# A change to a kernel

A Trainium2 kernel in Tile. Each change is traced through the code before it is run; then its result is given, and at the end why.

## The inputs

From the reference program:

~~~python
D_MODEL = 1024
BATCH = 1
SEQ = 1024
DEPTH = 2
PLE_DIM = 256
N_EVEN = (DEPTH + 1) // 2
N_ODD = DEPTH // 2
SSD_HEADS = 16
SSD_HEAD_DIM = 64
SSD_INNER = SSD_HEADS * SSD_HEAD_DIM
SSD_GROUPS = 2
SSD_HPG = SSD_HEADS // SSD_GROUPS
SSD_STATE = 128
SSD_CONV = 4
SSD_CHUNK = 128
SSD_XBC = SSD_INNER + 2 * SSD_GROUPS * SSD_STATE
SC_DIM = 1024
SC_CONV = 3
MIX_IN = SSD_INNER + SSD_XBC + SSD_HEADS + 3 * SC_DIM
MIX_OUT = SSD_INNER + SC_DIM
ATTN_HEADS = 16
ATTN_KV_HEADS = 4
ATTN_GROUP = ATTN_HEADS // ATTN_KV_HEADS
ATTN_HEAD_DIM = 64
WINDOW = 128
ATTN_BLOCK = 128
QKV_DIM = (ATTN_HEADS + 2 * ATTN_KV_HEADS) * ATTN_HEAD_DIM
D_FF = ((8 * D_MODEL + 3 * 256 - 1) // (3 * 256)) * 256
ALPHA = (2 * DEPTH) ** 0.25
BETA = (8 * DEPTH) ** -0.25
LN_EPS = 1e-5
RMS_EPS = 1e-5
kernel_name = 'hybrid_ssd_shortconv_swa_deepnorm'
~~~

The reference program's inputs, by name, type and shape:

~~~text
x: float32 [1, 1024, 1024]
p: float32 [2, 1, 1024, 256]
w_in_mix: float32 [1, 1024, 5648]
ssd_conv_w: float32 [1, 4, 1536]
ssd_conv_b: float32 [1, 1536]
ssd_dt_bias: float32 [1, 16]
ssd_a_log: float32 [1, 16]
ssd_d: float32 [1, 16]
ssd_norm_w: float32 [1, 1024]
sc_conv_w: float32 [1, 3, 1024]
w_out_mix: float32 [1, 2048, 1024]
w_qkv: float32 [1, 1024, 1536]
b_qkv: float32 [1, 1536]
attn_sinks: float32 [1, 16]
w_o: float32 [1, 1024, 1024]
b_o: float32 [1, 1024]
ln_mix_g: float32 [2, 1024]
ln_mix_b: float32 [2, 1024]
w_ffn_gate: float32 [2, 1024, 2816]
w_ffn_up: float32 [2, 1024, 2816]
w_ffn_down: float32 [2, 2816, 1024]
ln_ffn_g: float32 [2, 1024]
ln_ffn_b: float32 [2, 1024]
w_ple: float32 [2, 256, 1024]
w_ple_gate: float32 [2, 1024, 1024]
b_ple_gate: float32 [2, 1024]
~~~

## The kernel

This version passes the check below. Parts that the changes do not touch are left out, as marked.

~~~python
from contextlib import ExitStack
import concourse.bass as bass
import concourse.tile as tile
from concourse import mybir
from concourse._compat import with_exitstack
F32 = mybir.dt.float32
F32R = mybir.dt.float32r
AF = mybir.ActivationFunctionType
ALU = mybir.AluOpType
AX = mybir.AxisListType
PSUM = bass.MemoryType.PSUM
P = 128
NT = 1024
HB = 512
# ... lines 15 to 21 stand in the diff
EPS = 1e-5
NEG = -1.0e30
_VEC = [("conv_w", 48), ("conv_b", 12), ("ssd_d", 8), ("norm_w", 8), ("sc_w", 24), ("b_q", 8), ("b_k", 2), ("b_o", 8),
        ("ln_mix_g", 16), ("ln_mix_b", 16), ("ln_ffn_g", 16), ("ln_ffn_b", 16), ("b_ple", 16)]
VC = {}
_n = 0
for _name, _k in _VEC:
    VC[_name] = _n
    _n += _k
NVEC = _n
# ... lines 32 to 34 left out
def trunk(ctx: ExitStack, tc: tile.TileContext, xT, pT, w_in, w_dt, w_out, w_q, w_k, w_v, w_o, w_gate, w_up, w_down,
          w_pg, w_p, vecs, rows, consts, sel, out, dbg=None):
    nc = tc.nc
    V = nc.vector
    G = nc.gpsimd
    A = nc.scalar
    T = nc.tensor
    cpool = ctx.enter_context(tc.tile_pool(name="cpool", bufs=1))
    xpool = ctx.enter_context(tc.tile_pool(name="xpool", bufs=16))
    wpool = ctx.enter_context(tc.tile_pool(name="wpool", bufs=3))
    spool = ctx.enter_context(tc.tile_pool(name="spool", bufs=2))
    room = {}
    def open_rooms(*names):
        for n in names:
            c = ExitStack()
            kw = {"space": PSUM} if n.startswith("ps") else {"side": "right"}
            room[n] = c, c.enter_context(tc.tile_pool(name="room_" + n, bufs=8 if n == "r" else 1, reuse_waits="tile", **kw))
    def close_rooms(*names):
        for n in names:
            room.pop(n)[0].close()
    def pool(stack, name, bufs=1, side=None):
        return stack.enter_context(tc.tile_pool(name=name, bufs=bufs, side=side, reuse_waits="tile"))
    def bank(tag, name):
        if "ps8" in room:
            return room["ps8"][1].tile([P, HB], F32, tag="ps", name=name, bufs=8)
        return room["ps"][1].tile([P, HB], F32, tag=tag, name=name, bufs={"g": 2, "c": 1, "a": 3, "b": 2}[tag])
    gtags, gcount = ["g", "g", "c"], [0]
    cst = cpool.tile([P, 640], F32, name="cst")
    ident, tri, mask, ones = cst[:, 0:128], cst[:, 128:256], cst[:, 256:512], cst[:, 512:640]
    vec = cpool.tile([P, NVEC], F32, name="vec")
    row = cpool.tile([P, NROW], F32, name="row")
    mean = cpool.tile([P, P], F32, name="mean")
# ... lines 67 to 73 stand in the diff
    def hs(H):
        return slice(H * HB, (H + 1) * HB)
    def f4(pool, name, tag="f"):
        return (pool or room["r"][1]).tile([P, NT], F32, tag=tag, name=name)
    open_rooms("r", "ps")
    def x4(name, pool=None, tag="x"):
        return (pool or xpool).tile([P, 2, HB], F32R, tag=tag, name=name)
    def gps(name="g"):
        gcount[0] += 1
        return bank(gtags[gcount[0] % len(gtags)], name)
    def split(X, src, lo_eng=None):
        A.copy(X[:, 0, :], src)
        (lo_eng or V).tensor_sub(X[:, 1, :], src, X[:, 0, :].bitcast(F32))
    count = [0]
    wpools = [wpool]
    lo_eng = [V, G]
    def unit(ap, parts=1, at=None):
        k = count[0]
        count[0] += 1
        with tc.high_priority() if k >= 5 else ExitStack():
            st = spool.tile([P, KT, P], F32, tag="st", name="st")
            if at is None:
                wpools.append(wpools.pop(0))
            W = (at or wpools[-1]).tile([P, 2, KT, P], F32R, tag="w", name="W")
            for i in range(parts):
                ks = slice(i * KT // parts, (i + 1) * KT // parts)
                nc.sync.dma_start(st[:, ks], ap[:, ks])
                A.copy(W[:, 0, ks], st[:, ks])
                lo_eng[k % len(lo_eng)].tensor_sub(W[:, 1, ks], st[:, ks], W[:, 0, ks].bitcast(F32))
        return W
    def mm3(ps, W, i, X, first, last):
        T.matmul(ps, W[:, 0, i, :], X[:, 0, :], start=first, stop=False)
        T.matmul(ps, W[:, 0, i, :], X[:, 1, :], start=False, stop=False)
        T.matmul(ps, W[:, 1, i, :], X[:, 0, :], start=False, stop=last)
    def col(W, X, H, ps=None):
        ps = ps or gps()
        for i in range(KT):
            mm3(ps, W, i, X[i][H], i == 0, i == KT - 1)
        return ps
    def stt(out, in0, scalar, in1, op0, op1, eng=None):
        return (eng or V).scalar_tensor_tensor(out=out, in0=in0, scalar=scalar, in1=in1, op0=op0, op1=op1)
    def lag_order(n, lag):
        seq = []
        for i in range(n + lag):
            if i < n:
                seq.append((i, 0))
            if i >= lag:
                seq.append((i - lag, 1))
        return seq
    def dump(name, aps):
        if dbg is not None and name in dbg:
            for i, a in enumerate(aps):
                nc.sync.dma_start(dbg[name][i], a)
    class Norm:
        def __init__(self, pool, r, dst, g, b, base, X, new=None, centered=False):
            self.new, self.centered = new, centered
            self.pool, self.r, self.dst, self.g, self.b, self.base, self.X = pool, r, dst, g, b, base, X
# ... lines 131 to 137 stand in the diff
                sq = self.pool.tile([P, HB], F32, tag="lnt", name="lnt", bufs=2)
                A.activation(sq, rm, AF.Square)
                V.tensor_add(self.q[H], self.q[H], sq)
        def add(self, H, m):
            r, h = self.r, hs(H)
            if self.centered:
                return self.square(H, m)
            if m == 0:
                self.s[H] = self.pool.tile([P, HB], F32, tag="lns", name="lns", bufs=2)
            elif m == 1:
                V.tensor_add(self.s[H], r[0][:, h], r[1][:, h])
            elif m <= 3:
                V.tensor_add(self.s[H], self.s[H], r[m][:, h])
            if m == 3:
                sr = self.pool.tile([P, HB], F32R, tag="lnt", name="lnr", bufs=2)
                A.copy(sr, self.s[H])
                pp = bank("b", "lnp")
                T.matmul(pp, mean_r, sr, start=True, stop=True)
                self.piv[H] = pp
                stt(self.s[H], pp, -4.0, self.s[H], ALU.mult, ALU.add)
                for j in range(4):
                    V.tensor_sub(r[j][:, h], r[j][:, h], pp)
                    self.square(H, j)
            elif m > 3:
                V.tensor_sub(r[m][:, h], r[m][:, h], self.piv[H])
                self.square(H, m)
                V.tensor_add(self.s[H], self.s[H], r[m][:, h])
        def finish(self, H):
            r, h, X, dst = self.r, hs(H), self.X, self.dst
            rs = bank("a", "lnw")
            if self.centered:
                T.matmul(rs, mean, self.q[H], start=True, stop=True)
                sd = self.q[H]
                A.activation(sd, rs, AF.Sqrt, bias=eps)
                V.reciprocal(out=rs, in_=sd)
                return self.scale(H, rs)
            dl = bank("a", "lnd")
            T.matmul(dl, mean, self.s[H], start=True, stop=True)
            T.matmul(rs, mean, self.q[H], start=True, stop=True)
            d2 = self.pool.tile([P, HB], F32, tag="lnt", name="lnt", bufs=2)
            A.activation(d2, dl, AF.Square)
            sd = self.q[H]
            V.tensor_tensor(out=sd, in0=rs, in1=d2, op=ALU.subtract)
            A.activation(sd, sd, AF.Sqrt, bias=eps)
            for j in range(KT):
                V.tensor_sub(r[j][:, h], r[j][:, h], dl)
                if j == 3:
                    V.reciprocal(out=rs, in_=sd)
            self.scale(H, rs)
        def scale(self, H, rs):
            r, h, X, dst = self.r, hs(H), self.X, self.dst
            for j in range(KT):
                if dst[j] is None:
                    dst[j] = f4(None, f"r{j}")
                stt(r[j][:, h], r[j][:, h], vcol(self.g, self.base + j), rs, ALU.mult, ALU.mult)
                A.activation(dst[j][:, h], r[j][:, h], AF.Identity, bias=vcol(self.b, self.base + j))
                X[j][H] = self.new(j, H) if self.new else x4(f"x{j}{H}")
                split(X[j][H], dst[j][:, h], G if j % 2 == 0 else V)
    B11, B21, B22, T1, T3, T4, T2 = range(7)
    NPAIR = NFF // 2 - 1
    def ffn_half(w, H, X, sg, hC):
        wg, wu, f = w
        pg = col(wg, X, H)
        with tc.high_priority():
            A.activation(sg, pg, AF.Silu)
        pu = col(wu, X, H)
        with tc.high_priority():
            V.tensor_tensor(out=sg, in0=sg, in1=pu, op=ALU.mult)
            nc.sync.dma_start(hC[H, f], sg)
    def ffn_first(layer, X, tp, norm, extra):
        hC = tc.dram_tile([2, 2, P, HB], F32, name=f"hC{layer}")
        wpools[:] = [wpool]
        w = [(unit(w_gate[layer, 0]), unit(w_up[layer, 0]), 0),
             (unit(w_gate[layer, 1]), unit(w_up[layer, 1], at=extra[0]), 1)]
# ... lines 212 to 216 left out
    def ffn(layer, first, X, r, X2):
        w01, hC, (wq, cq) = first
        hT = tc.dram_tile([7, NPAIR, P, HB], F32, name=f"hT{layer}")
        xs = tc.dram_tile([KT, P, NT], F32, name=f"xs{layer}")
        xc = tc.dram_tile([KT, P, NT], F32, name=f"xc{layer}")
# ... lines 222 to 225 left out
        def two(pl, name, tag="T"):
            return pl.tile([P, 2, 2, HB], F32R, tag=tag, name=name)
# ... lines 228 to 236 left out
        for k in range(4):
# ... lines 238 to 243 left out
            for src, pl, to, eng in ((b, tb, Tb, V), (a, ta, Ta, G)):
# ... lines 245 to 250 left out
                t = two(pl, f"T{k}")
                sv = src.rearrange("p (b n) -> p b n", b=2)
                A.copy(t[:, :, 0, :], sv)
                eng.tensor_sub(t[:, :, 1, :], sv, t[:, :, 0, :].bitcast(F32))
                to.append((t[:, 0], t[:, 1]))
        Bv = {B11: [X[k][0] for k in range(4)], B21: [X[4 + k][0] for k in range(4)], B22: [X[4 + k][1] for k in range(4)],
              T1: [t[0] for t in Ta], T3: [t[1] for t in Ta], T4: [t[0] for t in Tb], T2: [t[1] for t in Tb]}
        def cast_sub(W, src, eng=None):
            A.copy(W[:, 0], src)
            (eng or V).tensor_sub(W[:, 1], src, W[:, 0].bitcast(F32))
        def weights(ap0, ap1):
            with tc.high_priority():
                a = spool.tile([P, KT, P], F32, tag="st", name="st")
                nc.sync.dma_start(a, ap0)
                b = spool.tile([P, KT, P], F32, tag="st", name="st")
                nc.sync.dma_start(b, ap1)
                def w8(name):
                    return wpool.tile([P, 2, KT, P], F32R, tag="w", name=name)
                lo, hi = slice(0, 4), slice(4, 8)
                wA = w8("wA")
# ... lines 271 to 276 left out
                wS = w8("wS")
# ... lines 278 to 280 left out
                wV = w8("wV")
                cast_sub(wV, b)
            return {B11: (wA, 0), B21: (wA, 4), T2: (wS, 0), B22: (wS, 4), T1: (wU, 0), T3: (wV, 0), T4: (wV, 4)}
        def prod(ps, Ws, which, first):
            W, o = Ws[which]
            for k in range(4):
                x = Bv[which][k]
                for j, (l, xl) in enumerate(((0, 0), (0, 1), (1, 0))):
                    T.matmul(ps, W[:, l, o + k, :], x[:, xl, :], start=first and k == 0 and j == 0, stop=k == 3 and j == 2,
                             skip_group_check=True)
        def seven(Ws, kind):
            c1_, c2_ = f4(None, "c1"), f4(None, "c2")
            h0, h1 = slice(0, HB), slice(HB, NT)
            def hp(f, *a, **k):
                with tc.high_priority():
                    f(*a, **k)
            x, y, z = bank("a", "px"), bank("a", "py"), bank("a", "pz")
            prod(x, Ws, B11, True)
            hp(A.copy, c1_[:, h0], x)
            prod(y, Ws, B21, True)
            hp(V.tensor_add, c1_[:, h0], c1_[:, h0], y)
            prod(x, Ws, T2, False)
            hp(A.copy, c1_[:, h1], x)
            prod(z, Ws, T1, True)
            hp(A.copy, c2_[:, h1], z)
            prod(x, Ws, T3, False)
            hp(V.tensor_add, c2_[:, h1], c2_[:, h1], x)
            if kind == "swap":
                prod(x, Ws, T4, False)
                prod(z, Ws, B22, False)
            else:
                prod(z, Ws, B22, False)
            hp(V.tensor_add, c1_[:, h1], c1_[:, h1], z)
            if kind != "swap":
                prod(x, Ws, T4, False)
            return c1_, c2_, x
        def load_t(src):
            t = f4(xpool, "tf", "x").rearrange("p (b n) -> p b n", b=2)
            nc.gpsimd.dma_start(t, src.rearrange("b p n -> p b n"))
            return t
        xsum = wq.tile([P, 2, NT], F32, tag="w", name="xsum")
        def token_steps():
            acc, new = xsum[:, 0], xsum[:, 1]
            nc.gpsimd.dma_start(acc, xs[0])
            for k in range(1, KT):
# ... lines 326 to 331 stand in the diff
                A.copy(acc[:, hs(H)], pm)
# ... lines 333 to 339 stand in the diff
            f = 2 * q + 2
            h0, h1 = slice(0, HB), slice(HB, NT)
            g1, g2, px = seven(weights(w_gate[layer, f], w_gate[layer, f + 1]), "")
            with tc.high_priority():
                A.activation(g1, g1, AF.Silu)
                A.activation(g2[:, h1], g2[:, h1], AF.Silu)
                A.activation(g2[:, h0], px, AF.Silu)
            if q:
# ... lines 348 to 354 stand in the diff
            V.tensor_tensor(out=u1, in0=u1, in1=g1, op=ALU.mult)
            def keep(t, at, n=2):
                nc.sync.dma_start(hT[at:at + n, q].rearrange("b p n -> p b n"), t.rearrange("p (b n) -> p b n", n=HB))
            keep(u2, B21)
            keep(u1[:, h0], B11, 1)
            next(token, None)
            n1, n2 = f4(xpool, "n1", "x"), f4(xpool, "n2", "x")
            V.tensor_sub(n1[:, h0], u1[:, h1], u1[:, h0])
            V.tensor_sub(n1[:, h1], u2[:, h1], u1[:, h1])
            V.tensor_sub(n2[:, h1], u2[:, h1], n1[:, h0])
            V.tensor_sub(n2[:, h0], u2[:, h0], n2[:, h1])
            keep(n1, T1)
            keep(n2, T4)
        c1.close()
        cq.close()
# ... lines 370 to 389 stand in the diff
                A.copy(t[:, :, 0], st)
                V.tensor_sub(t[:, :, 1], st, t[:, :, 0].bitcast(F32))
            return t
# ... lines 393 to 427 stand in the diff
                    st = spool.tile([P, KT, P], F32, tag="st", name="st")
                    for i in range(2):
                        src = w_down[layer, 2 * (q0 + 2 * kp + i) + 2 + j].rearrange("p (m e) c -> p m e c", e=2)[:, :, 0, :]
                        nc.sync.dma_start(st[:, 4 * i:4 * i + 4], src)
                    return w8(st, "wd", kp, (B11, B21)[j])
            raws, s1s = [], []
            def raw_load():
                with tc.high_priority() if ch else ExitStack():
# ... lines 436 to 452 stand in the diff
                if which == T2:
                    s1s.append(xpool.tile([P, 2, 4, P], F32, tag="x", name="s1"))
                    V.tensor_add(s1s[kp], a21, a22)
                    V.tensor_sub(a21, a11, a21)
                    V.tensor_sub(a11, s1s[kp], a11)
                    return a11
                if which == B22:
                    V.tensor_sub(a12, a12, a11)
                return {T1: s1s[kp], T3: a21, B22: a12, T4: a22}[which]
# ... lines 462 to 527 stand in the diff
            self.pool, self.tag = pool, tag
# ... lines 529 to 553 stand in the diff
            for H in range(2):
                pw = bank("a", "pw")
                hi, lo = Wp[m // 4]
                for i in range(2):
                    k = 2 * (m % 4) + i
                    T.matmul(pw, hi[:, k, :], PX[i][H][:, 0, :], start=i == 0, stop=False)
                    T.matmul(pw, hi[:, k, :], PX[i][H][:, 1, :], start=False, stop=False)
                    T.matmul(pw, lo[:, k, :], PX[i][H][:, 0, :], start=False, stop=i == 1)
                A.copy(t[:, hs(H)], pw)
            nc.gpsimd.dma_start(pws[layer, m].rearrange("h p n -> p h n"), t.rearrange("p (h n) -> p h n", h=2))
    def ple(layer, r, X, tp, norm, newX, spill):
        W = {}
        def pieces(m):
            with tc.high_priority():
                st = spool.tile([P, KT, P], F32, tag="st", name="st")
                nc.sync.dma_start(st, w_pg[layer, m])
                hi, lo = [xpool.tile([P, KT, P], F32R, tag="x", name=n) for n in ("wh", "wl")]
# ... lines 571 to 584 stand in the diff
            sg = tp.tile([P, HB], F32, tag="ft", name="sgm", bufs=2)
            n = HB // 2 if newX is None and (m, H) == (MT - 1, 1) else HB
            for c in range(0, HB, n):
                rc = r[m][:, H * HB + c:H * HB + c + n]
                for i in range(KT):
                    for j, (l, xl) in enumerate(((0, 0), (0, 1), (1, 0))):
                        T.matmul(ps[:, c:c + n], W[m][l][:, i, :], X[i][H][:, xl, c:c + n], start=i == j == 0,
                                 stop=i == KT - 1 and j == 2)
                with tc.high_priority():
                    A.activation(sg[:, c:c + n], ps[:, c:c + n], AF.Sigmoid, bias=vcol("b_ple", layer * 8 + m))
                    V.tensor_tensor(out=sg[:, c:c + n], in0=sg[:, c:c + n], in1=pw[:, c:c + n], op=ALU.mult)
                    V.tensor_add(rc, rc, sg[:, c:c + n])
                nc.gpsimd.dma_start(spill[m, :, H * HB + c:H * HB + c + n], rc)
            if newX is not None:
                newX[m][H] = x4(f"x{m}{H}")
                split(newX[m][H], r[m][:, hs(H)])
    def ffn_ple(layer, first, X, r, spill, more):
        X2, X3 = empty(), empty() if more else None
        close_rooms("ps")
        open_rooms("ps8")
        rr, c2, lnp, norm = ffn(layer, first, X, r, X2)
        ple(layer, rr, X2, lnp, norm, X3, spill)
        dump(f"x3_{layer}", rr)
        c2.close()
        wpools[:] = [wpool]
        lo_eng[:] = [V, G]
        close_rooms("ps8")
        open_rooms(*(["r", "ps"] if more else []))
        return X3
    def residual(ra, m, pl, src):
        ra[m] = f4(pl, f"ra{m}")
        nc.sync.dma_start(ra[m], src)
    def out_proj(Ws, X, r, norm, lag, scale=1.0, then=None):
        W = {}
        for m, H in lag_order(MT, lag):
            if H == 0:
                for i in range(3) if m == 0 else [m + 2] if m + 2 < MT else []:
                    W[i] = unit(Ws(i))
                if then is not None:
                    then(m)
            ps = col(W[m], X, H)
            with tc.high_priority():
                if scale == 1.0:
                    V.tensor_tensor(out=r[m][:, hs(H)], in0=r[m][:, hs(H)], in1=ps, op=ALU.add)
                else:
                    stt(r[m][:, hs(H)], r[m][:, hs(H)], scale, ps, ALU.mult, ALU.add)
            if norm is not None:
                if H == 0:
                    norm.add(0, m)
                elif m >= 2:
                    norm.add(1, m - 2)
                if (m, H) == (MT - 1, 0):
                    norm.finish(0)
        if norm is not None:
            norm.add(1, MT - 2)
            norm.add(1, MT - 1)
    def empty():
        return [[None, None] for _ in range(KT)]
    X = empty()
    xf = [f4(None, f"xf{j}") for j in range(KT)]
    early = []
    for H in range(2):
        for j in range(KT):
            nc.sync.dma_start(xf[j][:, hs(H)], xT[j].rearrange("p a b -> p (a b)")[:, hs(H)])
            if H == 0 and j in (0, 2):
                early.append(unit(w_in[8 + j // 2], 2 - j // 2))
            X[j][H] = x4(f"x{j}{H}")
            split(X[j][H], xf[j][:, hs(H)], V)
        if H == 0:
            nc.sync.dma_start(vec, vecs)
    YS = [None] * 8
    ysc = [None] * 8
    with ExitStack() as mctx:
        tcm = pool(mctx, "tcm")
        def t2(name):
            return tcm.tile([P, HB], F32, tag="t2", name=name, bufs=3)
        sctx = ExitStack()
        prectx = ExitStack()
# ... lines 663 to 666 left out
        V.tensor_scalar_mul(out=cwh, in0=vec[:, VC["conv_w"]:VC["conv_w"] + 60], scalar1=0.5)
# ... lines 668 to 670 left out
        def steps():
# ... lines 672 to 678 left out
            A.copy(Wdt[:, :, 0:16], wst)
            G.tensor_sub(Wdt[:, :, 16:32], wst, Wdt[:, :, 0:16].bitcast(F32))
            sst = f4(prep, "pre").rearrange("p (a b) -> p a b", b=P)
            nc.sync.dma_start(sst[:48], sel)
            A.copy(SEL[:48], sst[:48])
            dtT = [ts.tile([32, HB], F32, name="dtT", tag="h", bufs=3) for _ in range(2)]
# ... lines 685 to 743 left out
        def xbc_tiles(ns, Ws=None):
# ... lines 745 to 747 left out
            for H, n, W, pre, o in [(H, *a) for H in range(2) for a in zip(ns, Ws, pres, os)]:
                ps = col(W, X, H)
                A.copy(pre[:, hs(H)], ps)
                acc = o[:, hs(H)]
# ... lines 752 to 759 left out
        def ssd(g):
# ... lines 761 to 763 left out
            for Q in range(4):
# ... lines 765 to 767 left out
                for ci in range(2):
# ... lines 769 to 771 left out
                    tp = bank("b", "xst")
# ... lines 773 to 781 left out
                    if c < NCH - 1:
                        xw = ts.tile([P, HB], F32, tag="xw", name="xw")
                        V.tensor_tensor(out=xw.rearrange("p (h d) -> p h d", d=64), in0=v, in1=hb(dx), op=ALU.mult)
                        bp2 = bank("b", "bt")
                        T.transpose(bp2[:, 0:P], Bt_[:, cs], ident)
                        Btok = ts.tile([P, P], F32, tag="btok", name="btok", bufs=2)
                        A.copy(Btok, bp2[:, 0:P])
                        sp = bank("b", "st")
                        T.matmul(sp, Btok, xw, start=True, stop=True)
                        hn = ts.tile([P, HB], F32, tag="h", name="h", bufs=3)
                        if hprev is None:
                            A.copy(hn, sp)
                        else:
                            V.tensor_tensor(out=hn.rearrange("p (h d) -> p h d", d=64),
                                            in0=hprev.rearrange("p (h d) -> p h d", d=64), in1=hb(cd), op=ALU.mult)
                            V.tensor_tensor(out=hn, in0=hn, in1=sp, op=ALU.add)
                        hprev = hn
                qs = slice(Q * 256, (Q + 1) * 256)
                for p in range(4):
                    j = 4 * g + p
                    gp = bank("a", "seg")
# ... lines 803 to 806 left out
                    M = ts.tile([P, HB], F32, tag="m", name="m", bufs=3)
                    for k in range(2):
                        for ci in range(2):
                            a = (2 * Q + ci) * 16 + 8 * g + 2 * p + k
                            o = slice(k * 256 + ci * P, k * 256 + (ci + 1) * P)
                            V.tensor_scalar(out=M[:, o], in0=gp[:, o], scalar1=acs[:, a:a + 1], scalar2=0.0,
                                            op0=ALU.subtract, op1=ALU.min)
                    A.activation(M, M, AF.Exp)
                    V.tensor_tensor(out=M.rearrange("p (k q) -> p k q", k=2), in0=M.rearrange("p (k q) -> p k q", k=2),
                                    in1=cbm.rearrange("p c l -> p (c l)").unsqueeze(1).broadcast_to([P, 2, 256]), op=ALU.mult)
                    yd = bank("a", "yd")
# ... lines 818 to 821 left out
                    yo = bank("a", "yo")
                    lo = P if Q == 0 else 0
                    for ci in range(2):
                        if hin[ci] is not None:
# ... lines 826 to 831 left out
                    stt(y, y, vcol("ssd_d", j), yd[:, 0:256], ALU.mult, ALU.add)
                    V.tensor_tensor(out=e2[:, lo:], in0=e2[:, lo:], in1=yo[:, lo:256], op=ALU.mult)
                    V.tensor_add(y[:, lo:], y[:, lo:], e2[:, lo:])
        def group(g):
            if g == 0:
                YS[0:2] = xbc_tiles((0, 1), early)
# ... lines 838 to 843 left out
        lo_eng[:] = [G]
# ... lines 845 to 847 left out
        cctx = ExitStack()
        def centres():
            cp = pool(cctx, "cen", bufs=2, side="right")
            units = [(l, f) for l in range(2) for f in range(NFF)]
            ts_ = {}
            for i in range(len(units) + 1):
                if i < len(units):
                    l, f = units[i]
                    ts_[i] = cp.tile([P, KT, P], F32, tag="c", name="dc")
                    nc.gpsimd.dma_start(ts_[i], w_down[l, f])
                if i >= 1:
# ... lines 859 to 864 stand in the diff
            if j == 2:
                sctx.close()
                ysp = pool(mctx, "ysp", bufs=6)
            Wc, Wh, Wb = unit(w_in[28 + j]), unit(w_in[36 + j]), unit(w_in[20 + j])
            pre = f4(prep, "spre")
            o = f4(bcp[0] if j < 2 else ysp, f"ysc{j}")
            ysc[j] = o
            for H in range(2):
                pc = col(Wc, X, H)
                t = t2("c")
                A.copy(t, pc)
# ... lines 876 to 880 left out
                V.tensor_tensor(out=pre[:, hs(H)], in0=t, in1=ph, op=ALU.mult)
                acc = o[:, hs(H)]
                A.activation(acc, pre[:, hs(H)], AF.Copy, scale=vcol("sc_w", j * 3 + 2))
                for s in (1, 2):
                    lo, hi = max(H * HB, s), (H + 1) * HB
                    stt(o[:, lo:hi], pre[:, lo - s:hi - s], vcol("sc_w", j * 3 + 2 - s), o[:, lo:hi], ALU.mult, ALU.add)
                pb = col(Wb, X, H)
                V.tensor_tensor(out=acc, in0=acc, in1=pb, op=ALU.mult)
# ... lines 889 to 891 left out
        lo_eng[:] = [V, G]
        for _ in cs:
# ... lines 894 to 896 left out
        rctx = ExitStack()
# ... lines 898 to 905 left out
        def rms(g, q):
            for H in range(2):
                vp = bank("b", "rms")
                T.matmul(vp, ones, q[H], start=True, stop=True)
                A.activation(q[H], vp, AF.Sqrt, bias=eps, scale=1.0 / 512.0)
                V.reciprocal(out=q[H], in_=q[H])
                for jj in range(4):
                    m = 4 * g + jj
                    y = YS[m][:, hs(H)]
                    stt(y, y, vcol("norm_w", m), q[H], ALU.mult, ALU.mult)
        for g in range(2):
            q = [tcm.tile([P, HB], F32, tag="rq", name="rq", bufs=2) for _ in range(2)]
            for jj in range(4):
                m = 4 * g + jj
                W = unit(w_in[m])
# ... lines 921 to 925 left out
                for H in range(2):
                    th = t2("zt")
                    A.activation(th, zps[H], AF.Tanh, scale=0.5)
                    stt(th, th, 1.0, zps[H], ALU.add, ALU.mult)
                    y = YS[m][:, hs(H)]
                    stt(y, th, 0.5, y, ALU.mult, ALU.mult)
# ... lines 932 to 953 left out
        for H in range(2):
# ... lines 955 to 957 left out
    X = empty()
    norm = Norm(Tp, ra, r, "ln_mix_g", "ln_mix_b", 0, X)
    out_proj(lambda m: w_out[m, 0], XY, ra, norm, LAG)
    first = ffn_first(0, X, Tp, norm, extra)
# ... lines 962 to 964 left out
    X = ffn_ple(0, first, X, r, xmid, True)
    def attend(m, t, jj, q, kh, kl, vt, o, ta):
# ... lines 967 to 987 left out
        V.tensor_tensor(out=es, in0=sk, in1=nm, op=ALU.subtract)
        V.tensor_scalar_mul(out=nm, in0=nm, scalar1=-1.0)
# ... lines 990 to 994 left out
        V.tensor_tensor(out=den, in0=den, in1=es, op=ALU.add)
        V.reciprocal(out=den, in_=den)
# ... lines 997 to 1000 left out
        for hd in range(2):
            tp = bank("b", "pt")
# ... lines 1003 to 1016 left out
    with ExitStack() as actx:
# ... lines 1018 to 1022 left out
        for t in range(2):
            W = unit(w_k[t])
# ... lines 1025 to 1039 left out
        for b in range(8):
            ps = gps("v")
            H, o = b // 4, (b % 4) * P
            for i in range(KT):
                wv = Wv[i // 4].rearrange("p l (k n) m -> p l k (n m)", n=2)
                xh, xl = X[i][H][:, 0, o:o + P], X[i][H][:, 1, o:o + P]
# ... lines 1046 to 1051 left out
        for m in range(MT):
            t = m // 4
            W = unit(w_q[m])
# ... lines 1055 to 1078 left out
    X = empty()
# ... lines 1080 to 1083 left out
    norm = Norm(Tp, ra, r, "ln_mix_g", "ln_mix_b", 8, X)
    out_proj(lambda m: w_o[m], XO, ra, norm, LAG, then=reload)
    first = ffn_first(1, X, Tp, norm, extra)
# ... lines 1087 to 1150 left out
def build(d, dbg_names=()):
# ... lines 1152 to 1154 left out
    for name in _ARGS:
        arrays[f"in_{name}"] = d[name]
        args.append(nc.dram_tensor(f"in_{name}", d[name].shape, F32, kind="ExternalInput").ap())
    args.append(nc.dram_tensor("out_0_dram", (KT, P, NT), F32, kind="ExternalOutput").ap())
    dbg = {n: nc.dram_tensor("dbg_" + n, (KT, P, NT), F32, kind="ExternalOutput").ap() for n in dbg_names}
# ... lines 1160 to 1169 left out
~~~

## The check

Each version is built for the chip and then run in the instruction-level simulator with its race detector on. The run must end, and the outputs must be finite and agree with the reference within bounds. A version can fail by a data race, a semaphore race, a deadlock, NaN or inf, wrong values, a read of memory that it has not written, or a refusal by the build. The simulator fills memory that was never written with NaN and refuses most reads of bytes that still belong to an earlier tile. Tile gives a tile its slot at its first write; tiles of one tag take their slots in the order in which the code first writes them, while other ready work may be reordered; a deadlock over slots is found when the kernel is built. The race detector takes semaphore waits and drains, with what follows from them, as order. Queue order serves between TensorE's matmuls and transposes, except in the row-tile case below; on another engine it does not order a compute instruction's write after an earlier compute instruction's read, whatever the distance. It also counts as data races, when nothing orders them, two engines on one PSUM bank and 32-partition quadrant, reads included; two matmuls from different row tiles of one tiling mode into one bank and quadrant; and two Pool instructions in which different Q7 cores both read or both write the same 16 partitions, the cores being counted from each operand's start partition. A wait on an engine's compute instruction covers its earlier compute instructions. Most reads of SBUF or PSUM bytes last written under another tensor's name are refused, padding included.

## Change 1, to the kernel above

~~~diff
--- before.py
+++ after.py
@@ -15,7 +15,7 @@
 KT = 8
 MT = 8
 LAG = 4
-PLAG = 6
+PLAG = 4
 NFF = 22
 NCH = 8
 ALPHA = 4.0 ** 0.25
@@ -67,7 +67,7 @@
     mean_r = cpool.tile([P, P], F32R, name="mean_r")
     eps = cpool.tile([P, 1], F32, name="eps")
     V.memset(eps, EPS)
-    cen = vec[:, 0:2 * NFF].rearrange("p (l n) -> p l n", l=2)
+    cen = vec[:, 0:64].rearrange("p (l n) -> p l n", l=2)
     def vcol(name, i):
         c = VC[name] + i
         return vec[:, c:c + 1]
@@ -131,7 +131,7 @@
             self.s, self.piv, self.q = {}, {}, {}
         def square(self, H, m):
             rm = self.r[m][:, hs(H)]
-            if m == 0:
+            if H not in self.q:
                 self.q[H] = self.pool.tile([P, HB], F32, tag="lnq", name="lnq", bufs=2)
                 A.activation(self.q[H], rm, AF.Square)
             else:
@@ -326,6 +326,7 @@
                 nc.gpsimd.dma_start(new, xs[k])
                 yield
                 G.tensor_add(acc, acc, new)
+            yield
             for H in range(2):
                 pm = bank("a", "xm")
                 T.matmul(pm, mean, acc[:, hs(H)], start=True, stop=True)
@@ -333,7 +334,7 @@
             for k in range(KT):
                 nc.gpsimd.dma_start(new, xs[k])
                 yield
-                V.tensor_sub(new, new, acc)
+                G.tensor_sub(new, new, acc)
                 nc.gpsimd.dma_start(xc[k], new)
         token = token_steps()
         for q in range(NPAIR):
@@ -348,7 +349,8 @@
                 next(token, None)
             u1, u2, px = seven(weights(w_up[layer, f], w_up[layer, f + 1]), "")
             if q == NPAIR - 1:
-                early = [[load_t(hT[w, i:i + 2]) for i in (0, 2)] for w in (B11, B21)]
+                hh = [load_t(hC[H]) for H in range(2)]
+                early = [load_t(hT[B11, i:i + 2]) for i in (0, 2)]
             with tc.high_priority():
                 V.tensor_tensor(out=u2[:, h0], in0=g2[:, h0], in1=px, op=ALU.mult)
             V.tensor_tensor(out=u2[:, h1], in0=u2[:, h1], in1=g2[:, h1], op=ALU.mult)
@@ -370,20 +372,19 @@
         close_rooms("r")
         c2 = ExitStack()
         fe = pool(c2, "fe")
-        wraw = pool(c2, "wraw", bufs=4)
+        wraw = pool(c2, "wraw", bufs=6)
         ft = pool(c2, "ft")
         lnp = pool(c2, "lnp", side="right")
-        chunks = [(0, 4), (4, 4), (8, 2)]
+        chunks = [(0, 6), (6, 4)]
         rr = [f4(ft if m == KT - 1 else xpool, f"rr{m}", "rl" if m == KT - 1 else "x") for m in range(KT)]
-        def residuals(ms, rx):
-            for m in ms:
-                t = rx.pop(0)
-                stt(rr[m], t, ALPHA, rr[m], ALU.mult, ALU.add)
-        turn = [0]
-        def t8(name):
-            i = turn[0] % 6
-            turn[0] += 1
-            return (fe if i < 2 else ft).tile([P, 2, 2, HB], F32R, tag="t", name=name, bufs=2 if i < 2 else 4)
+        places = [fe, fe, ft, ft]
+        def t8(name, pl=None):
+            if pl is None:
+                pl = places[0]
+                places.append(places.pop(0))
+            return pl.tile([P, 2, 2, HB], F32R, tag="t", name=name, bufs=2)
+        def wr(name, dtype=F32R):
+            return wraw.tile([P, 2, KT, P], dtype, tag="wr", name=name)
         def split_t(st):
             t = t8("tt")
             with tc.high_priority():
@@ -393,35 +394,58 @@
         x8 = {}
         def new(j, H):
             if j % 2 == 0:
-                x8[H] = wraw.tile([P, 2, 2, HB], F32R, tag="wr", name=f"x{j}{H}") if H == 1 and j >= 4 else t8(f"x{j}{H}")
+                if (j >= 4) == (H == 0):
+                    x8[H] = t8(f"x{j}{H}", (ft, fe)[H])
+                else:
+                    x8[H] = wr(f"x{j}{H}").rearrange("p a (b c) m -> p (a b c m)", b=2).rearrange("p (k l n) -> p k l n", k=2, l=2)
             return x8[H][:, j % 2]
         norm = Norm(lnp, rr, rr, "ln_ffn_g", "ln_ffn_b", 8 * layer, X2, new, True)
         touched = set()
-        def add(m, H, ps):
+        def add(m, H, ps, last=False):
             o = rr[m][:, hs(H)]
             with tc.high_priority():
                 if (m, H) in touched:
                     V.tensor_tensor(out=o, in0=o, in1=ps, op=ALU.add)
                 else:
                     A.copy(o, ps)
+                if last:
+                    norm.add(H, m)
             touched.add((m, H))
+        def centred(W, src, c):
+            A.activation(W[0], src, AF.Identity, bias=c)
+            stt(W[1], src, c, W[0].bitcast(F32), ALU.add, ALU.subtract)
+        Wd = []
+        for i in range(2):
+            with tc.high_priority():
+                st = spool.tile([P, KT, P], F32, tag="st", name="st")
+                nc.sync.dma_start(st, w_down[layer, i])
+                W = wpool.tile([P, 2, KT, P], F32R, tag="w", name="W")
+                centred((W[:, 0], W[:, 1]), st, cen[:, layer, i:i + 1])
+            Wd.append(W)
+        hh = [split_t(t) for t in hh]
+        for H in range(2):
+            for m in range(MT):
+                ps = bank("a", "dn")
+                for i in range(2):
+                    mm3(ps, Wd[i], m, hh[H][:, i], i == 0, i == 1)
+                add(m, H, ps)
+        reads = {B11: (0, 0), B21: (0, 0), T2: (0, 1), T1: (1, 1), T3: (1, 1), B22: (0, 1), T4: (1, 0)}
         for ch, (q0, n) in enumerate(chunks):
+            end = ch == len(chunks) - 1
             kps = range(n // 2)
-            def w8(src, name, kp, which, src_centred=False):
+            def w8(src, name, kp, which):
                 W = wpool.tile([P, 2, KT, P], F32R, tag="w", name=name)
                 w = W.rearrange("p l (k m) c -> p l k m c", k=2)
                 if len(src.shape) == 3:
                     src = src.rearrange("p (k m) c -> p k m c", k=2)
-                if src_centred:
+                if which in (T3, B22):
                     A.copy(w[:, 0], src)
                     V.tensor_sub(w[:, 1], src, w[:, 0].bitcast(F32))
                     return W
                 for i in range(2):
                     f = 2 * (q0 + 2 * kp + i) + 2
-                    c = f if which == B11 else f + 1
-                    c = cen[:, layer, c:c + 1]
-                    A.activation(w[:, 0, i], src[:, i], AF.Identity, bias=c)
-                    stt(w[:, 1, i], src[:, i], c, w[:, 0, i].bitcast(F32), ALU.add, ALU.subtract)
+                    c = NFF + f // 2 - 1 if which == T1 else f if which == B11 else f + 1
+                    centred((w[:, 0, i], w[:, 1, i]), src[:, i], cen[:, layer, c:c + 1])
                 return W
             def direct(kp, j):
                 with tc.high_priority():
@@ -436,17 +460,11 @@
                     v = {}
                     for j in (0, 1) if ch else (1, 0):
                         for kp in kps:
-                            t = wraw.tile([P, 2, KT, P], F32, tag="wr", name="wr")
+                            t = wr("wr", F32)
                             for i in range(2):
                                 (nc.sync if ch else nc.gpsimd).dma_start(t[:, i], w_down[layer, 2 * (q0 + 2 * kp + i) + 2 + j])
                             v[kp, j] = t.rearrange("p k (m e) c -> p k m e c", e=2)
                     raws.extend([(v[kp, 0], v[kp, 1]) for kp in kps])
-            def centre_raws(kp):
-                for j in range(2):
-                    for i in range(2):
-                        f = 2 * (q0 + 2 * kp + i) + 2 + j
-                        t = raws[kp][j][:, i]
-                        A.activation(t, t, AF.Identity, bias=cen[:, layer, f:f + 1])
             def left(kp, which):
                 a, b = raws[kp]
                 a11, a21, a12, a22 = a[:, :, :, 0, :], a[:, :, :, 1, :], b[:, :, :, 0, :], b[:, :, :, 1, :]
@@ -462,66 +480,48 @@
             xb, yb = [bank("a", f"dx{p}") for p in range(4)], None
             raw_load()
             rx = []
-            for step, which in enumerate((B11, B21, T2, T1, T3, B22, T4)):
-                into_x = step % 2 == 0
-                if step in (1, 3):
+            if end:
+                PX = ple_inputs(layer, wr)
+            for step, which in enumerate((B11, B21, T2, T3, T4, T1, B22) if end else (B11, B21, T2, T1, T3, B22, T4)):
+                fresh = which in (B11, B21, T1)
+                if which in (B21, T1):
                     yb = [bank("a", f"dy{p}") for p in range(4)]
-                bs = xb if into_x else yb
-                fresh = step in (0, 1, 3)
+                bs = yb if which in (B21, T1, B22) else xb
+                if end and which == T1:
+                    places[:] = [fe, fe]
+                    Wp = ple_weights(layer)
                 for kp in kps:
-                    if step == 0 or step == 1 and ch:
+                    if which == B11 or which == B21 and ch:
                         W = direct(kp, step)
-                    elif step == 1:
+                    elif which == B21:
                         with tc.high_priority():
                             W = w8(raws[kp][step][:, :, :, 0, :], "wd", kp, which)
                     else:
                         with tc.high_priority():
-                            W = w8(left(kp, which), "wd", kp, which, True)
+                            W = w8(left(kp, which), "wd", kp, which)
                     q = q0 + 2 * kp
-                    if step == 1:
-                        centre_raws(kp)
-                    tt = split_t(early[step][kp] if ch == 0 and step < 2 else load_t(hT[which, q:q + 2]))
-                    for i in range(2):
-                        kk = 2 * kp + i
-                        t = tt[:, i]
-                        for p in range(4):
+                    tt = split_t(early.pop(0) if early else load_t(hT[which, q:q + 2]))
+                    for p in range(4):
+                        for i in range(2):
+                            kk = 2 * kp + i
                             for j, (l, xl) in enumerate(((0, 0), (0, 1), (1, 0))):
-                                T.matmul(bs[p], W[:, l, 4 * i + p, :], t[:, xl, :], start=fresh and kk == 0 and j == 0,
+                                T.matmul(bs[p], W[:, l, 4 * i + p, :], tt[:, i, xl, :], start=fresh and kk == 0 and j == 0,
                                          stop=kk == n - 1 and j == 2, skip_group_check=True)
-                if ch == 1:
-                    residuals([[], [0], [1], [2], [3], [4, 5], [6, 7]][step], rx)
+                if ch == 0:
+                    for t, m in rx:
+                        stt(rr[m], t, ALPHA, rr[m], ALU.mult, ALU.add)
+                    rx = []
                     for m in [[0], [1], [2], [3], [4, 5], [6, 7], []][step]:
-                        rx.append(f4(xpool, "rx", "x"))
-                        nc.gpsimd.dma_start(rx[-1], xc[m])
+                        rx.append((f4(xpool, "rx", "x"), m))
+                        nc.gpsimd.dma_start(rx[-1][0], xc[m])
+                e, H = reads[which]
                 for p in range(4):
-                    for m, H in {B11: [(0, 0)], B21: [(0, 0)], T2: [(0, 1)], T1: [(1, 1)], T3: [(1, 1)], B22: [(0, 1)], T4: [(1, 0)]}[which]:
-                        add(2 * p + m, H, bs[p])
-        loaded = ple_load(layer, wraw, t8)
-        hh = [split_t(load_t(hC[H])) for H in range(2)]
+                    add(2 * p + e, H, bs[p], end and which in (B21, T4, T1, B22))
+                if end and which == T4:
+                    norm.finish(0)
         lo_eng[:] = [V]
-        Wd = []
-        for i in range(2):
-            with tc.high_priority():
-                st = spool.tile([P, KT, P], F32, tag="st", name="st")
-                nc.sync.dma_start(st, w_down[layer, i])
-                W = wpool.tile([P, 2, KT, P], F32R, tag="w", name="W")
-                c = cen[:, layer, i:i + 1]
-                A.activation(W[:, 0], st, AF.Identity, bias=c)
-                stt(W[:, 1], st, c, W[:, 0].bitcast(F32), ALU.add, ALU.subtract)
-            Wd.append(W)
-        for H in range(2):
-            for m in range(MT):
-                ps = bank("a", "dn")
-                for i in range(2):
-                    mm3(ps, Wd[i], m, hh[H][:, i], i == 0, i == 1)
-                add(m, H, ps)
-                with tc.high_priority() if H == 0 else ExitStack():
-                    norm.add(H, m)
-            if H == 0:
-                ple_products(layer, *loaded, range(4))
-                norm.finish(0)
-                ple_products(layer, *loaded, range(4, MT))
-                wpools[:] = [wpool] * 3 + [As(wraw, "wr")] * 2
+        wpools[:] = [wpool]
+        ple_products(layer, PX, Wp, range(MT))
         return rr, c2, lnp, norm
     class As:
         def __init__(self, pool, tag):
@@ -529,25 +529,27 @@
         def tile(self, shape, dtype, tag, name):
             return self.pool.tile(shape, dtype, tag=self.tag, name=name)
     pws = tc.dram_tile([2, KT, 2, P, HB], F32, name="pws")
-    def ple_load(layer, wraw, t8):
+    def ple_inputs(layer, wr):
         PX = []
         for kt in range(2):
             st = spool.tile([P, KT, P], F32, tag="st", name="st")
             nc.sync.dma_start(st, pT[layer, kt])
+            t = wr(f"p{kt}").rearrange("p l (h a) b -> p l h (a b)", h=2)
             sv = st.rearrange("p (h a) b -> p h (a b)", h=2)
-            t = wraw.tile([P, 2, 2, HB], F32R, tag="wr", name=f"p{kt}")
-            A.copy(t[:, :, 0], sv)
-            G.tensor_sub(t[:, :, 1], sv, t[:, :, 0].bitcast(F32))
-            PX.append((t[:, 0], t[:, 1]))
+            A.copy(t[:, 0], sv)
+            G.tensor_sub(t[:, 1], sv, t[:, 0].bitcast(F32))
+            PX.append((t[:, :, 0], t[:, :, 1]))
+        return PX
+    def ple_weights(layer):
         Wp = []
         for i in range(2):
             st = spool.tile([P, KT, P], F32, tag="st", name="st")
             nc.sync.dma_start(st, w_p[layer, i])
-            t = t8(f"wp{i}").rearrange("p a b n -> p a (b n)").rearrange("p a (k m) -> p a k m", m=P)
-            A.copy(t[:, 0], st)
-            G.tensor_sub(t[:, 1], st, t[:, 0].bitcast(F32))
-            Wp.append((t[:, 0], t[:, 1]))
-        return PX, Wp
+            t = [xpool.tile([P, KT, P], F32R, tag="x", name=f"wp{i}") for _ in range(2)]
+            A.copy(t[0], st)
+            G.tensor_sub(t[1], st, t[0].bitcast(F32))
+            Wp.append(t)
+        return Wp
     def ple_products(layer, PX, Wp, ms):
         for m in ms:
             t = f4(xpool, "pwt", "x")
@@ -571,14 +573,19 @@
                 A.copy(hi, st)
                 V.tensor_sub(lo, st, hi.bitcast(F32))
             return hi, lo
-        for m in range(4):
-            W[m] = pieces(m)
+        def weight(m):
+            if 3 <= m < 7:
+                W[m] = pieces(m)
+            else:
+                w = unit(w_pg[layer, m])
+                W[m] = w[:, 0], w[:, 1]
+        for m in range(5):
+            weight(m)
         for m, H in lag_order(MT, PLAG):
             if H == 0 and m == 2:
                 norm.finish(1)
-            if H == 0 and m >= 4:
-                w = unit(w_pg[layer, m])
-                W[m] = w[:, 0], w[:, 1]
+            if H == 0 and m >= 5:
+                weight(m)
             pw = tp.tile([P, HB], F32, tag="pw", name="pwt", bufs=2)
             nc.gpsimd.dma_start(pw, pws[layer, m, H])
             ps = bank("a", "pg")
@@ -859,6 +866,8 @@
                     l, f = units[i - 1]
                     t = ts_.pop(i - 1)
                     A.activation(t, t, AF.Identity, scale=-1.0 / 1024.0, accum_out=cen[:, l, f:f + 1])
+                    if f % 2 and f > 1:
+                        V.tensor_add(cen[:, l, NFF + f // 2 - 1:NFF + f // 2], cen[:, l, f - 1:f], cen[:, l, f:f + 1])
                     yield
         cs = centres()
         for j in range(8):
~~~

### Trace

1. Hunks in order.
- `PLAG` 6→4: `ple` order, tags "x", "w".
- `cen` widens to `vec[:, 0:64]`, 32 columns per layer.
- `Norm.square` allocates "lnq" on first call per H.
- `token_steps`: one more `yield`; the subtract moves to GpSimd.
- Last q trip: `hh` (2 "x" tiles), `early` (2 instead of 4).
- `wraw` 4→6 bufs; chunks (0,6),(6,4); `t8` uses `fe`, `ft`, 2 slots each; `wr` helper.
- `new`: X2 in "t" or "wr"; `add` gains `last`; the `Wd`/`hh` block moves before the chunks; `w8` centres per product.
- `centre_raws` removed.
- Product loop: new end order, `PX`, `Wp`, residuals in chunk 0, `norm.finish(0)` after T4.
- `ple_inputs` ("wr"), `ple_weights` ("x").
- `ple`: `pieces` for m=3..6.
- `centres`: pair sums into `cen` columns 22..31.

2. `cen`. Layer 1 now covers `vec` columns 32..63; conv_w and conv_b fill 0..59, ssd_d fills 60..67. In `centres`, f=3,5,..,21 writes column `NFF + f // 2 - 1` = 22..31. For l=1 that is `vec` 54..63, so f=15..21 overwrite ssd_d[0..3]. The reader `vcol("ssd_d", j)` reads 60..63 for g=0 only. `cs = centres()` is created after the `group` code and `lo_eng[:] = [G]`, and l=1, f=15 is unit 37 of 44, stepped at the earliest in the `for j in range(8)` loop. The calls of `group` are left out. `sctx.close()` comes at `j == 2`, and nothing printed calls `ssd(0)` late. All accesses go through the one tile `vec`, so Tile orders them as traced. Columns 0..59 are copied into `cwh` earlier. No corruption is shown.

3. Centring. Old values: raws centred, a += c_f, b += c_{f+1}. New, with raw operands: `s1 = a21 + a22` needs c_f + c_{f+1}; T1 reads `NFF + f // 2 - 1` with even f. For f=2 that is column 22, written at centres f=3 as cen[2]+cen[3]; f=20 gives 31 = cen[20]+cen[21]. T2: `a11 = s1 - a11` needs c_{f+1}, and gets `f + 1`. T3: `a11 - a21` needs 0, copied plainly. B22: `a12 - (s1 - a11)` needs c_{f+1} − c_{f+1} = 0, plain. T4: a22 needs `f + 1`. B11 f, B21 f+1. All seven agree.

4. End order B11, B21, T2, T3, T4, T1, B22. `direct(kp, step)` still sees step 0 and 1. `left` needs only T2 before T1, T3, T4, B22. xb collects B11 → (0,0), +T2 → (0,1), +T3 → (1,1), +T4 → (1,0), as before. yb is fresh at T1 → (1,1), +B22 → (0,1). Last contribution per output: (even,0) B21, (odd,0) T4, (odd,1) T1, (even,1) B22, which matches `which in (B21, T4, T1, B22)`. `norm.add(0, ·)` starts at m=0 and `norm.add(1, ·)` at m=1, covered by `H not in self.q`. `stop=kk == n - 1`: each bank still ends on i=1, j=2 with p outermost.

5. Who writes `rr` first? The `Wd` block copies all 16 halves through `A.copy(o, ps)`. Residuals load at chunk 0 steps 0..5 and apply at steps 1..6, all eight m, before the end chunk squares. `xc`: the generator now has 7+1+8 = 16 yields, so the store of `xc[7]` needs call 17. Calls: 9 (`if q:`) + 10 = 19. Written before it is read.

6. PSUM "ps", 8 slots. In the end chunk xb holds 4, and B21's yb is released after its adds. `norm.finish(0)` takes `rs` from those. xb is released after T4's adds, so T1's four banks fit: rs + 4 = 5. `ple_products` finds 3 or more free.

7. "x" slots (16) at q=9. X holds 12 (X[0..3][0], X[4..7][0], X[4..7][1] through `Bv`; X[0..3][1] only until its last readers, in lines left out). `hh` 2 + `early` 2 is equal to the old four `early`. `n1`, `n2` wait for X, whose last readers are the traced `seven` matmuls. `early[0]` reads `hT[B11, 0:2]`, written at q=0,1. Then hh 2, early 2, rr 7, n1/n2 2 = 13.

8. "x" in the end chunk and `ple`. rr 7 + `Wp` 4 + load tiles = about 12; `pwt` adds 1. `Wp` dies with `ple_products`. Pieces m=3,4 take 4; m=5,6 take 4 more: 7+8 = 15. `lag_order(8,4)`: (0..3,0), (4,0),(0,1),(5,0),(1,1),(6,0),(2,1),(7,0),(3,1),(4..7,1). newX allocations at layer 0: after (4,0), 7+4+5 = 16. (0,1) needs a 17th slot for `newX[0][1]`.

9. Can a slot be freed before (0,1)'s split? Holders: rr0..6, pieces 3 (last read at (3,1)), pieces 4 (read at (4,1)), newX[0..4][0] (read by the next layer). rr[0] is last read by `split(newX[0][1], r[0][:, hs(1)])`, which is the write needing the slot. rr[1] is released only after its own split at (1,1), first written later in tag order. Pieces 3 is released after the (3,1) matmuls. Do those depend on the stalled write? Tag order after `newX[0][1]`: pieces 5 (wh, wl) at (5,0), whose `A.copy(hi, st)` waits. Other ready work may be reordered: the (3,1) matmuls need X2[·][1], W[3] and a bank. Their bank is allocated after those of (5,0), (1,1), (6,0), (2,1), (7,0) under the single tag "ps". The bank of (5,0) is first written by a matmul on W[5], which is pieces 5, which waits behind `newX[0][1]`. So (3,1) cannot get its bank.

10. Recount of the holders. `rr` has 7 in xpool (m=7 in `ft`). `weight(m)` for `range(5)`: 0,1,2 in "w" (3 slots), 3,4 in "x", two tiles each. newX at (0,0),(1,0),(2,0),(3,0),(4,0): 5. Total 16. `r`, old X, `Wp`, `pwt`, `hh` are dead and free. `rr[0]` cannot go early, since the split's first write `A.copy(X[:, 0, :], src)` reads it. The old code held pieces 0..3 (8) + 7 = 15, newX[0][0] the 16th, and newX[1][0] a 17th at (1,0) with pieces 0 live until (0,1). That count disagrees with a version that passes.

11. Resolving it. In the old order W[4], W[5] were `unit`s in "w", and nothing on TensorE depended on "x": all H=0 matmuls, then (0,1), ran and freed pieces 0, so newX writes simply lagged. The new order differs: pieces 5 sits in "x" behind `newX[0][1]`, and banks follow tag order. Cycle: `newX[0][1]` needs a slot → only pieces 3 or 4, or rr, can free one → (3,1)'s bank follows (5,0)'s → (5,0) needs pieces 5 → behind `newX[0][1]`. rr[1] needs (1,1), also behind (5,0). Whether pieces 5 ("wh") and newX share the tag: both use `tag="x"`. The cycle stands for layer 0, where `newX` is not None.

12. Remaining. "t": fe/ft alternate two slots; after T4, `ft` holds X2[4..7][0], and `places[:] = [fe, fe]` avoids it. "wr": 4 raws + 2 PX take 6 slots; chunk 0's six are released by then, but `new(0,0)` needs a seventh at `finish(0)`. The a-raws are dead only after B22 reads a11 in `left`; `w8` for T1/B22 needs no "wr" slot, so it lags without a cycle. SBUF: `wraw` +16 KiB, `ft` "t" −16 KiB.

13. Weighing. The arithmetic closes, and the ssd_d overlap shows no fault on the printed lines. The "x" slot cycle of steps 8 to 11 holds on every schedule and is expected to be found when the kernel is built.

Verdict before the run: it deadlocks (chance of passing: 30 in 100).

### Result

The version deadlocked.

~~~text
DeadlockException: Deadlock detected!
Tile st_10717 (needed by I-10719, InstDMACopy from kernel.py::100) is waiting for a slot of tag 'st' (without tag= or offset=, a tile's tag is its name) of pool 'spool' (bufs=2); all of that tag's slots are held by st_10565, st_10641.
Tile x01_10562 (needed by I-10563, InstTensorCopy from kernel.py::85) is waiting for a slot of tag 'x' of pool 'xpool' (bufs=16); all of that tag's slots are held by rr0_8538, rr1_8539, rr2_8540, rr3_8541, rr4_8542, rr5_8543, rr6_8544, wh_10305, wh_10311, wl_10306, wl_10312, x00_10347, x10_10382, x20_10457, x30_10492, x40_10527.
Tile pwt_10647 (needed by I-10648, InstDMACopy from kernel.py::590) is waiting for a slot of tag 'pw' of pool 'lnp' (bufs=2); all of that tag's slots are held by pwt_10571, pwt_10606.
If the tiles on a line above must be live at the same time, raise bufs= for their tag or give some of them another tag.
  line 1175, in kernel: nc, arrays = build(_layout(inputs))
  line 1169, in build: with tile.TileContext(nc) as tc:
~~~

## Trying a fix

Steps 8, 9 and 11 found it: `x01` lacks an "x" slot beside seven `rr`, four `wh`/`wl` and five `x00` to `x40`. `st_10717` and `pwt_10647` wait in consequence. `3 <= m < 7` set it off; here weights 5 and 6 are kept out of "x", and "w" frees one after each of (0,1) and (1,1).

~~~diff
--- before.py
+++ after.py
@@ -575,5 +575,5 @@
             return hi, lo
         def weight(m):
-            if 3 <= m < 7:
+            if 3 <= m < 5:
                 W[m] = pieces(m)
             else:
~~~

Weights 5, 6 and 7 take the "w" slots of weights 0, 1 and 2, whose last matmuls precede them in program order. TensorE then reaches (3,1) without `newX[0][1]`; weight 3 frees two "x" slots, and each later split releases an `rr`. The seven `rr` and four weight tiles cover the eleven outstanding `newX` tiles. Remaining risks are the overwritten `ssd_d` columns, whose readers are partly left out, and faults the stopped build hid. Chance of passing: 83 in 100.

The patched version passed the check.

The run confirms that weights 5 and 6 in "w" break the cycle; the patched version was not run on a chip. For the `ssd_d` overlap, whose readers stand partly on left-out lines, the evidence is only that the simulated outputs stayed within bounds. "each later split releases an `rr`" is false: only the H=1 splits do. The patch cures the fault and gives up holding weights 5 and 6 outside "w". By count "wr" could also have held them, with four of its six slots taken by X2.

## Why change 1 failed

The rule comes from the check and the code: tiles of one tag are first written in code order, so a tile that waits for a slot holds back every later tile of its tag, and with it the matmuls that would free the slot, where their banks come after that of a matmul whose weights wait in the same tag. The kernel before the change also overfilled "x", but weights 4 to 7 were `unit`s outside it, so (0,1) ran and freed pieces 0. The cycle holds for any schedule.

On a chip. The build stops while the instructions are being ordered, so no program exists and nothing reaches a chip.

The trace in hindsight. Steps 8 to 11 decided it.

Step 11 is false in one detail: "all H=0 matmuls, then (0,1)". With `PLAG = 6`, (0,1) follows (6,0), so seven H=0 trips precede it and (7,0) comes after. The conclusion stands. Step 8's "about 12" for the end chunk leaves out the two `s1` tiles, which `left` puts in "x" at T2 and T1 reads; with them it is about 14, still under 16.

Step 2 rested on the left-out calls of `group`, step 7 on left-out lines about X[0..3][1]. The patched version keeps the `cen` overlap with ssd_d, the centring and the product order, so its pass settles those doubts in the simulator only. The trace named no second fault.

To carry over. When a change shortens a lag or moves matmul weights into a tag that also receives outputs, count that tag's live tiles at the first trip of the lagged half. If it is full, check whether the matmul that frees a slot comes after one whose weights wait in the same tag.
